# A change to a kernel

A Trainium2 kernel in Tile for eight cores. Each change is traced through the code before it is run; then its result is given, and at the end why.

## The inputs

From the reference program:

~~~python
D_MODEL = 1024
BATCH = 1
SEQ = 512
DEPTH = 1
N_HEADS = 8
HEAD_DIM = 64
ATTN_WIDTH = N_HEADS * HEAD_DIM
MOBA_BLOCK = 256
MOBA_TOPK = 3
Q_CHUNK = 128
SSM_GROUP = 16
SSM_GROUPS = 32
SSM_WIDTH = SSM_GROUP * SSM_GROUPS
SSM_STATE = 64
DT_MIN = 1e-3
DT_MAX = 1e-1
D_FF = 2816
EPS = 1e-6
IN_WIDTH = 3 * ATTN_WIDTH + SSM_WIDTH + 2 * D_MODEL
SPLIT_POINTS = (ATTN_WIDTH, 2 * ATTN_WIDTH, 3 * ATTN_WIDTH, 3 * ATTN_WIDTH + SSM_WIDTH,
                3 * ATTN_WIDTH + SSM_WIDTH + D_MODEL)
kernel_name = "hybrid_moba_s5_macaron"
_drawn_inputs = setup_float32
def setup_float32(seed: int = 0) -> dict:
    key = jax.random.key(0)
    ks = jax.random.split(key, 32)
    L = DEPTH
    f32 = jnp.float32
    def w(k, shape, fan_in):
        return jax.random.normal(k, shape, f32) * fan_in ** -0.5
    def gain(k, shape):
        return 1.0 + 0.02 * jax.random.normal(k, shape, f32)
    n = jnp.arange(SSM_STATE, dtype=f32)
    lam_re = -0.5 + 0.01 * jax.random.normal(ks[10], (L, SSM_GROUPS, SSM_STATE), f32)
    lam_im = math.pi * n + 0.01 * jax.random.normal(ks[11], (L, SSM_GROUPS, SSM_STATE), f32)
    log_dt = jax.random.uniform(ks[12], (L, SSM_GROUPS), f32, math.log(DT_MIN), math.log(DT_MAX))
    return {
        "x": jax.random.normal(ks[0], (BATCH, SEQ, D_MODEL), f32),
        "ffn1_norm": gain(ks[1], (L, D_MODEL)),
        "ffn1_w_gate": w(ks[2], (L, D_MODEL, D_FF), D_MODEL),
        "ffn1_w_up": w(ks[3], (L, D_MODEL, D_FF), D_MODEL),
        "ffn1_w_down": w(ks[4], (L, D_FF, D_MODEL), D_FF),
        "mix_norm": gain(ks[5], (L, D_MODEL)),
        "w_in": w(ks[6], (L, D_MODEL, IN_WIDTH), D_MODEL),
        "w_attn_up": w(ks[7], (L, ATTN_WIDTH, D_MODEL), ATTN_WIDTH),
        "ssm_lambda_re": lam_re,
        "ssm_lambda_im": lam_im,
        "ssm_log_dt": log_dt,
        "ssm_b_re": w(ks[13], (L, SSM_GROUPS, SSM_STATE, SSM_GROUP), 2 * SSM_GROUP),
        "ssm_b_im": w(ks[14], (L, SSM_GROUPS, SSM_STATE, SSM_GROUP), 2 * SSM_GROUP),
        "ssm_c_re": w(ks[15], (L, SSM_GROUPS, SSM_GROUP, SSM_STATE), 2 * SSM_STATE),
        "ssm_c_im": w(ks[16], (L, SSM_GROUPS, SSM_GROUP, SSM_STATE), 2 * SSM_STATE),
        "ssm_d": jax.random.normal(ks[17], (L, SSM_WIDTH), f32),
        "w_ssm_glu": w(ks[18], (L, SSM_WIDTH, 2 * D_MODEL), SSM_WIDTH),
        "w_out": w(ks[19], (L, D_MODEL, D_MODEL), D_MODEL),
        "ffn2_norm": gain(ks[20], (L, D_MODEL)),
        "ffn2_w_gate": w(ks[21], (L, D_MODEL, D_FF), D_MODEL),
        "ffn2_w_up": w(ks[22], (L, D_MODEL, D_FF), D_MODEL),
        "ffn2_w_down": w(ks[23], (L, D_FF, D_MODEL), D_FF),
        "final_norm": gain(ks[24], (D_MODEL,)),
    }
def setup_float32(seed=0):
    import zlib
    import numpy as np
    out = dict(_drawn_inputs(seed))
    spreads = {}
    factors = {'ffn1_norm': 6.06,
     'mix_norm': 8.0,
     'ssm_lambda_re': 64.0,
     'ssm_lambda_im': 42.76,
     'ssm_log_dt': 44.16,
     'ssm_b_re': 61.216,
     'ssm_b_im': 62.296,
     'ssm_c_re': 60.176,
     'ssm_c_im': 61.352,
     'ffn2_norm': 7.618,
     'final_norm': 8.142}
    for name, (base, spread) in spreads.items():
        noise = np.random.default_rng([zlib.crc32(name.encode()), seed]).standard_normal(out[name].shape)
        drawn = base * np.exp(spread * noise) if base else spread * noise
        out[name] = __import__('jax').numpy.asarray(drawn.astype(out[name].dtype))
    for name, factor in factors.items():
        out[name] = (out[name] * factor).astype(out[name].dtype)
    return out
def setup_inputs():
    return {k: jnp.asarray(v).astype(jnp.bfloat16) for k, v in setup_float32(0).items()}
~~~

## The kernel

This version passes the check below. Parts that the changes do not touch are left out, as marked.

~~~python
import math
import numpy as np
import ml_dtypes
import concourse.bass as bass
from concourse import mybir
from concourse.libnrt import CoreAddress, get_dma_mask_from_physical, logical_to_physical_core_id
ACT = mybir.ActivationFunctionType
ALU = mybir.AluOpType
AX = mybir.AxisListType
BF = mybir.dt.bfloat16
F32 = mybir.dt.float32
FH = mybir.dt.float16
XS = 1.0 / 16.0
AS = 1.0 / 32.0
GROUPS = [list(range(8))]
ALL8 = ("core_a", "core_b", "hbm")
EPS = 1e-6
FT = (128, 128, 96)
FO = (0, 128, 256)
PB = (0, 1, 6, 7)
def input_shard_spec():
    return {
# ... lines 23 to 37 left out
def kernel(tc, ins, outs):
# ... lines 39 to 59 left out
    with tc.tile_pool(name="wp", bufs=1) as wp, tc.tile_pool(name="sp", bufs=1) as sp, tc.tile_pool(
        name="wk", bufs=2
    ) as wk, tc.tile_pool(name="ps", bufs=1, space=bass.MemoryType.PSUM) as pp, tc.manual_schedule(
        engines={mybir.EngineType.PE, mybir.EngineType.DVE, mybir.EngineType.Activation, mybir.EngineType.SP}
    ):
        turn = [0, 0]
        def bank(n, shape, dtype=F32):
            return pp.tile(shape, dtype, name=f"bk{n}", tag=f"bk{n}")
        def psum(shape, dtype=F32):
            turn[0] += 1
            return bank((turn[0] - 1) % 6, shape, dtype)
        def psum2(shape, dtype=F32):
            turn[1] += 1
            return bank(6 + (turn[1] - 1) % 2, shape, dtype)
        I32 = mybir.dt.int32
        def rsqrt(o, v, shape, name):
            b = wk.tile(shape, I32, name=name + "b")
            yield nc.vector.tensor_scalar(b[:], v.bitcast(I32), 1, None, op0=ALU.logical_shift_right)
            yield nc.vector.tensor_scalar(o.bitcast(I32), b[:], -1.0, 1597463007.0, op0=ALU.mult, op1=ALU.add)
            a = wk.tile(shape, F32, name=name + "a")
            for _ in range(2):
                yield nc.vector.tensor_tensor(a[:], o, o, op=ALU.mult)
                yield nc.vector.scalar_tensor_tensor(a[:], a[:], -0.5, v, op0=ALU.mult, op1=ALU.mult)
                yield nc.vector.scalar_tensor_tensor(o, a[:], 1.5, o, op0=ALU.add, op1=ALU.mult)
        def interleave(*chains):
            live = [iter(c) for c in chains]
            while live:
                for c in list(live):
                    if next(c, live) is live:
                        live.remove(c)
        gn1_row = sp.tile([8, 128], BF, name="gn1_row")
        nc.scalar.dma_start(out=gn1_row[:], in_=ins["ffn1_norm"][0, :].rearrange("(k p) -> k p", p=128))
        zero = sp.tile([128, 512], BF, name="zero")
        nc.vector.memset(zero[:], 0.0)
        def keep_clock(n, ps_):
            for _ in range(n):
                nc.tensor.matmul(ps_[:], zero[:, 0:128], zero[:], start=True, stop=True)
        psz = psum([128, 512])
        keep_clock(5, psz)
        ident_t = sp.tile([128, 128], BF, name="ident_t")
        nc.gpsimd.memset(ident_t[:], 0.0)
        nc.gpsimd.affine_select(
            out=ident_t[:], in_=ident_t[:], compare_op=ALU.not_equal, fill=1.0, base=0, pattern=[[-1, 128]],
            channel_multiplier=1,
        )
        ident = ident_t[:]
        xr = sp.tile([128, 4, 1024], BF, name="xr", tag="t0")
        wg1 = wp.tile([128, 8, 352], BF, name="wg1", tag="wgt")
        wu1 = wp.tile([128, 8, 352], BF, name="wu1", tag="wut")
# ... lines 109 to 117 left out
        cf = sp.tile([128, 329], F32, name="cf")
        nc.sync.dma_start(out=cf[:], in_=cf_d[:, :])
        cbf = sp.tile([128, 384], BF, name="cbf")
        nc.sync.dma_start(out=cbf[:], in_=cbf_d[:, :])
        xo = sp.tile([64, 1024], BF, name="xo")
        nc.sync.dma_start(out=xo[:], in_=ins["x"][0, bass.ds(pid * 64, 64), :])
        wd1 = wp.tile([128, 3, 1024], BF, name="wd1")
        nc.sync.dma_start(out=wd1[:, 0:2, :], in_=ins["ffn1_w_down"][0, 0:256, :].rearrange("(k p) d -> p k d", p=128))
        nc.sync.dma_start(out=wd1[0:96, 2, :], in_=ins["ffn1_w_down"][0, 256:352, :])
        lam = sp.tile([128, 2, 3], BF, name="lam")
        ldv = ins["ssm_log_dt"][0].rearrange("(a b) -> b a", b=2)
        for b in range(2):
            nc.gpsimd.dma_start(out=lam[b * 64:(b + 1) * 64, :, 2:3], in_=ldv[b, :].partition_broadcast(64).unsqueeze(2))
        nc.gpsimd.dma_start(out=lam[:, :, 0:1], in_=ins["ssm_lambda_re"][0].rearrange("(a b) p -> (b p) a", b=2).unsqueeze(2))
        nc.gpsimd.dma_start(out=lam[:, :, 1:2], in_=ins["ssm_lambda_im"][0].rearrange("(a b) p -> (b p) a", b=2).unsqueeze(2))
        mask = cbf[:, 128:256]
        jd = cbf[:, 256:384]
# ... lines 135 to 138 left out
        gn_row = sp.tile([16, 128], BF, name="gn_row")
        for i, n in enumerate(("mix_norm", "ffn2_norm")):
            nc.sync.dma_start(out=gn_row[i * 8:(i + 1) * 8, :], in_=ins[n][0, :].rearrange("(k p) -> k p", p=128))
        warm = sp.tile([1, 8], F32, name="warm")
        nc.vector.memset(warm[:], 0.0)
        def act_table(func):
            nc.scalar.activation(out=warm[:], in_=warm[:], func=func)
        act_table(ACT.Exp)
        bld = sp.tile([128, 2, 2, 16], BF, name="bld")
        for i, n in enumerate(("ssm_b_re", "ssm_b_im")):
            nc.gpsimd.dma_start(out=bld[:, i, :, :], in_=ins[n][0].rearrange("(a b) p h -> (b p) a h", b=2))
        cld = sp.tile([32, 2, 128], BF, name="cld")
        for i, n in enumerate(("ssm_c_re", "ssm_c_im")):
            for a in range(2):
                nc.gpsimd.dma_start(
                    out=cld[a * 16:(a + 1) * 16, i, :].rearrange("h (b p) -> h b p", b=2),
                    in_=ins[n][0, 2 * a:2 * a + 2].rearrange("b h p -> h b p"),
                )
        dld = sp.tile([128, 4], BF, name="dld")
        dv = ins["ssm_d"][0].rearrange("(g h) -> h g", h=16)
        for l in range(8):
            nc.gpsimd.dma_start(out=dld[l * 16:(l + 1) * 16, :], in_=dv)
        wi = wp.tile([128, 8, 512], BF, name="wi")
        wiv = ins["w_in"][0].rearrange("(k p) f -> p k f", p=128)
# ... lines 163 to 168 left out
        qa = sp.tile([66, 512], FH, name="qa")
        ka = sp.tile([66, 512], FH, name="ka")
        nc.sync.dma_start(out=ka[64:66, :], in_=kb_d[bass.ds(pid, 1), 0:2, :].rearrange("o r s -> (o r) s"))
        nc.sync.dma_start(out=qa[64:66, :], in_=kb_d[0, 2:4, :])
        wau = wp.tile([128, 4, 1024], BF, name="wau")
        wgl = wp.tile([128, 4, 2048], BF, name="wgl")
# ... lines 175 to 179 left out
        wo = wp.tile([128, 8, 1024], BF, name="wo")
        wg2 = wp.tile([128, 8, 352], BF, name="wg2", tag="wgt")
        wu2 = wp.tile([128, 8, 352], BF, name="wu2", tag="wut")
        wd2 = wp.tile([128, 3, 1024], BF, name="wd2")
        identh = sp.tile([128, 128], FH, name="identh")
        nc.vector.tensor_copy(identh[:], ident)
        idxs = sp.tile([128, 128], BF, name="idxs")
        nc.vector.tensor_scalar(idxs[:], ident, XS, None, op0=ALU.mult)
        onesm = sp.tile([128, 128], BF, name="onesm")
        nc.vector.memset(onesm[:], 1.0 / 1024.0)
        selb = sp.tile([128, 4, 240], FH, name="selb")
        nc.gpsimd.memset(selb[:], 0.0)
        nc.gpsimd.affine_select(
            out=selb[64:128, :, 112:128], in_=selb[64:128, :, 112:128], compare_op=ALU.not_equal, fill=1.0,
            base=0, pattern=[[-16, 4], [-1, 16]], channel_multiplier=1,
        )
        sel2 = sp.tile([128, 8, 112], FH, name="sel2")
        nc.gpsimd.memset(sel2[:], 0.0)
        nc.gpsimd.affine_select(
            out=sel2[:, :, 48:64], in_=sel2[:, :, 48:64], compare_op=ALU.not_equal, fill=1.0,
            base=0, pattern=[[-16, 8], [-1, 16]], channel_multiplier=1,
        )
        pb = sp.tile([128, 2, 2, 240], FH, name="pb")
        nc.gpsimd.memset(pb[:], 0.0)
        gn = sp.tile([128, 24], F32, name="gn")
        g1x = sp.tile([128, 8], F32, name="g1x")
        ssx = sp.tile([128, 16], F32, name="ssx")
        rsx = sp.tile([128, 4], F32, name="rsx")
        hT = sp.tile([128, 8, 512], FH, name="hT", tag="t2")
        psgu = [psum([128, 512]) for _ in range(4)]
        pst = {}
        def xtrans(k):
            pst[k] = psum2([128, 512], BF)
            for t in range(4):
                nc.tensor.transpose(pst[k][:, t * 128:(t + 1) * 128], xr[:, t, k * 128:(k + 1) * 128], ident)
        def xsquares(q):
            for t in range(4):
                junk = wk.tile([128, 256], BF, name="junk")
                xv = xr[:, t, q * 256:(q + 1) * 256]
                acc = ssx[:, 4 * t + q:4 * t + q + 1]
                if t == 0 or (t == 1 and q < 3):
                    nc.scalar.activation(out=junk[:], in_=xv, func=ACT.Square, accum_out=acc)
                else:
                    nc.vector.scalar_tensor_tensor(junk[:], xv, 1.0, xv, op0=ALU.mult, op1=ALU.mult, accum_out=acc)
        def xquarter(q):
            for k in (2 * q, 2 * q + 1):
                xtrans(k)
            if q == 0:
                psg = psum([128, 8], BF)
                nc.tensor.transpose(psg[:], gn1_row[:], ident[0:8, 0:8])
                nc.vector.tensor_scalar(g1x[:], psg[:], XS, None, op0=ALU.mult)
            else:
                xsquares(q)
            k = 2 * q
            if q < 3:
                nc.vector.tensor_scalar(hT[:, k, :], pst[k][:], g1x[:, k:k + 1], None, op0=ALU.mult)
            else:
                nc.scalar.activation(out=hT[:, k, :], in_=pst[k][:], func=ACT.Copy, scale=g1x[:, k:k + 1])
            k += 1
# ... lines 239 to 241 left out
        def gu1(q, fs):
            for f in fs:
                for k in (2 * q, 2 * q + 1):
                    for i, w in enumerate((wg1, wu1)):
                        nc.tensor.matmul(
                            psgu[2 * f + i][0:FT[f], :], w[:, k, FO[f]:FO[f] + FT[f]], hT[:, k, :],
                            start=(k == 0), stop=(k == 7),
                        )
        lamf = sp.tile([128, 2, 3], F32, name="lamf")
        lr = lamf[:, :, 0]
        li = lamf[:, :, 1]
        dt = sp.tile([128, 2], F32, name="dt")
# ... lines 254 to 263 left out
        msx = sp.tile([128, 4], F32, name="msx")
        def rms0():
            yield nc.vector.tensor_reduce(
                out=msx[:], in_=ssx[:].rearrange("p (t h) -> p t h", h=4), axis=AX.X, op=ALU.add
            )
            yield nc.vector.tensor_scalar(
                msx[:], msx[:], XS * XS / 1024.0, EPS * XS * XS, op0=ALU.mult, op1=ALU.add
            )
            yield from rsqrt(rsx[:], msx[:], [128, 4], "rx")
        lrdt = sp.tile([128, 2], F32, name="lrdt")
        th = sp.tile([128, 2], F32, name="th")
        MAGIC = 12582912.0
        C1 = 6.28125
        C2 = 2 * math.pi - C1
        PI = 3.1415925
        def reduce_angle(ang, shape, name):
            n = wk.tile(shape, F32, name=name + "n")
            yield nc.vector.tensor_scalar(n[:], ang, 1.0 / (2 * math.pi), MAGIC, op0=ALU.mult, op1=ALU.add)
            yield nc.vector.tensor_scalar(n[:], n[:], -MAGIC, None, op0=ALU.add)
            yield nc.vector.scalar_tensor_tensor(ang, n[:], -C1, ang, op0=ALU.mult, op1=ALU.add)
            yield nc.vector.scalar_tensor_tensor(ang, n[:], -C2, ang, op0=ALU.mult, op1=ALU.add)
        sines = []
        def sincos(ang, shape, sin_out, cos_out, name):
            m = wk.tile(shape, F32, name=name + "m")
            m2 = wk.tile(shape, F32, name=name + "m2")
            yield nc.vector.tensor_scalar(m[:], ang, math.pi / 2, -2 * math.pi, op0=ALU.is_gt, op1=ALU.mult)
            yield nc.vector.tensor_scalar(m2[:], ang, PI, -PI, op0=ALU.min, op1=ALU.max)
            yield nc.vector.scalar_tensor_tensor(m[:], ang, math.pi / 2, m[:], op0=ALU.add, op1=ALU.add)
            yield nc.vector.tensor_scalar(m[:], m[:], PI, -PI, op0=ALU.min, op1=ALU.max)
            sines.append((sin_out, m2))
            sines.append((cos_out, m))
        def emit_sines():
            while sines:
                o, m = sines.pop(0)
                nc.scalar.activation(out=o, in_=m[:], func=ACT.Sin)
        sh9 = [128, 2, 9]
        mg = sp.tile(sh9, F32, name="mg")
        ph = sp.tile(sh9, F32, name="ph")
        den = sp.tile([128, 2], F32, name="den")
        tq = sp.tile([128, 2], F32, name="tq")
        ar = sp.tile(sh9, F32, name="ar")
        ai = sp.tile(sh9, F32, name="ai")
        rs0 = sp.tile([128, 512], F32, name="rs0")
        sh64 = [128, 2, 64]
        an64 = sp.tile(sh64, F32, name="an64")
        cosT = sp.tile(sh64, F32, name="cosT")
        sinT = sp.tile(sh64, F32, name="sinT")
        jb = jramp.unsqueeze(1).to_broadcast(sh9)
        def poles():
            yield nc.vector.tensor_tensor(den[:], lr, lr, op=ALU.mult)
            yield nc.vector.tensor_tensor(tq[:], li, li, op=ALU.mult)
            yield nc.vector.tensor_tensor(den[:], den[:], tq[:], op=ALU.add)
            yield nc.vector.tensor_tensor(th[:], li, dt[:], op=ALU.mult)
            yield nc.vector.tensor_tensor(lrdt[:], lr, dt[:], op=ALU.mult)
            yield nc.vector.tensor_tensor(ph[:], th[:].unsqueeze(2).to_broadcast(sh9), jb, op=ALU.mult)
            yield nc.vector.tensor_tensor(mg[:], lrdt[:].unsqueeze(2).to_broadcast(sh9), jb, op=ALU.mult)
            nc.scalar.activation(out=mg[:], in_=mg[:], func=ACT.Exp)
            act_table(ACT.Silu)
            yield nc.vector.reciprocal(den[:], den[:])
            yield from reduce_angle(ph[:], sh9, "r9")
            yield from sincos(ph[:], sh9, ai[:], ar[:], "s9")
        def phases():
            yield nc.vector.tensor_tensor(
                an64[:], ph[:, :, 8:9].to_broadcast(sh64), cramp.unsqueeze(1).to_broadcast(sh64), op=ALU.mult
            )
            yield from reduce_angle(an64[:], sh64, "r64")
            yield from sincos(an64[:], sh64, sinT[:], cosT[:], "s64")
        interleave(rms0(), poles())
        emit_sines()
        rsh = sp.tile([128, 4], FH, name="rsh")
        nc.vector.tensor_copy(rsh[:], rsx[:])
        psrb = psum([128, 512])
        for t in range(4):
            nc.tensor.matmul(
                psrb[:, t * 128:(t + 1) * 128], rsh[:, t:t + 1].to_broadcast([128, 128]), identh[:], start=True, stop=True
            )
        nc.scalar.copy(out=rs0[:], in_=psrb[:])
        gu1(3, (1,))
        def tail(wg, wu, rhs, pa, pb_):
            for k in range(8):
                for i, w in enumerate((wg, wu)):
                    for h in range(2):
                        nc.tensor.matmul(
                            pa[h * 64:h * 64 + 64, i, :], w[:, k, 256:320], rhs(k, h, 2),
                            start=(k == 0 and i == 0), stop=(k == 7), skip_group_check=True,
                        )
            for k in range(8):
                for i, w in enumerate((wg, wu)):
                    for q in range(4):
                        nc.tensor.matmul(
                            pb_[q * 32:q * 32 + 32, i, :], w[:, k, 320:352], rhs(k, q, 4),
                            start=(k == 0 and i == 0), stop=(k == 7), skip_group_check=True,
                        )
        rst = sp.tile([128, 384], F32, name="rst")
        def tail_scales(rs):
            for h in range(2):
                r = slice(h * 64, h * 64 + 64)
                nc.gpsimd.tensor_copy(rst[r, 0:256], rs[r, h * 256:h * 256 + 256])
            for q in range(4):
                r = slice(q * 32, q * 32 + 32)
                nc.gpsimd.tensor_copy(rst[r, 256:384], rs[r, q * 128:q * 128 + 128])
        def tail_glu(pa, pb_, o):
            for p, c0, n, parts in ((pa, 0, 256, 2), (pb_, 256, 128, 4)):
                r = rst[:, c0:c0 + n]
                tg = wk.tile([128, 512], F32, name="tg")
                nc.vector.tensor_tensor(tg[:, 0:n], p[:, 0, :], r, op=ALU.mult)
                sg = wk.tile([128, 512], FH, name="sg")
                nc.scalar.activation(out=sg[:, 0:n], in_=tg[:, 0:n], func=ACT.Silu)
                tu = wk.tile([128, 512], FH, name="tu", tag="tu")
                nc.vector.scalar_tensor_tensor(tu[:, 0:n], p[:, 1, :], AS, r, op0=ALU.mult, op1=ALU.mult)
                w = 128 // parts
                for i in range(parts):
                    src = slice(i * w, i * w + w)
                    dst = slice(0, 64) if parts == 2 else slice(64, 96)
                    nc.vector.tensor_tensor(
                        o(None, dst, i, parts), o(sg[:, 0:n], src, i, parts), o(tu[:, 0:n], src, i, parts), op=ALU.mult
                    )
        tail_scales(rs0)
        pta, ptb = psum2([128, 2, 256]), psum2([128, 2, 128])
        tail(wg1, wu1, lambda k, i, n: hT[:, k, i * 512 // n:(i + 1) * 512 // n], pta, ptb)
        act1 = sp.tile([128, 3, 512], FH, name="act1")
        def glu(n, pg, pu, rs, o):
            tg = wk.tile([128, 512], F32, name="tg")
            nc.vector.tensor_tensor(tg[0:n, :], pg[0:n, :], rs[0:n, :], op=ALU.mult)
            sg = wk.tile([128, 512], FH, name="sg")
            nc.scalar.activation(out=sg[0:n, :], in_=tg[0:n, :], func=ACT.Silu)
            tu = wk.tile([128, 512], FH, name="tu", tag="tu")
            nc.vector.scalar_tensor_tensor(tu[0:n, :], pu[0:n, :], AS, rs[0:n, :], op0=ALU.mult, op1=ALU.mult)
            return lambda: nc.vector.tensor_tensor(o(0), o(sg), o(tu), op=ALU.mult)
        nc.gpsimd.tensor_tensor(ar[:], ar[:], mg[:], op=ALU.mult)
        nc.gpsimd.tensor_tensor(ai[:], ai[:], mg[:], op=ALU.mult)
        nr = sp.tile([128, 2], F32, name="nr")
        t3 = sp.tile([128, 2], F32, name="t3")
        fr = sp.tile([128, 2], F32, name="fr")
        fi = sp.tile([128, 2], F32, name="fi")
        nc.gpsimd.tensor_scalar(nr[:], ar[:, :, 1], -1.0, None, op0=ALU.add)
        nc.gpsimd.tensor_tensor(fr[:], nr[:], lr, op=ALU.mult)
        nc.gpsimd.tensor_tensor(tq[:], ai[:, :, 1], li, op=ALU.mult)
        nc.gpsimd.tensor_tensor(fi[:], ai[:, :, 1], lr, op=ALU.mult)
        nc.gpsimd.tensor_tensor(t3[:], nr[:], li, op=ALU.mult)
        nc.gpsimd.tensor_tensor(fr[:], fr[:], tq[:], op=ALU.add)
        nc.gpsimd.tensor_tensor(fi[:], fi[:], t3[:], op=ALU.subtract)
        nc.gpsimd.tensor_tensor(fr[:], fr[:], den[:], op=ALU.mult)
        nc.gpsimd.tensor_tensor(fi[:], fi[:], den[:], op=ALU.mult)
        def run(chain):
            interleave(chain)
        def cmul(V, o_r, o_i, xr_, xi_, yr_, yi_, shape, name, neg=None):
            a1 = sp.tile(shape, F32, name="cm1" + name, tag="cm1" + name)
            a2 = sp.tile(shape, F32, name="cm2" + name, tag="cm2" + name)
            yield V.tensor_tensor(a1[:], xr_, yr_, op=ALU.mult)
            yield V.tensor_tensor(a2[:], xi_, yi_, op=ALU.mult)
            yield V.tensor_tensor(o_r, a1[:], a2[:], op=ALU.subtract)
            a3 = sp.tile(shape, F32, name="cm3" + name, tag="cm3" + name)
            a4 = sp.tile(shape, F32, name="cm4" + name, tag="cm4" + name)
            yr_, yi_ = neg or (yr_, yi_)
            yield V.tensor_tensor(a3[:], xr_, yi_, op=ALU.mult)
            yield V.tensor_tensor(a4[:], xi_, yr_, op=ALU.mult)
            yield V.tensor_tensor(o_i, a3[:], a4[:], op=ALU.add)
        bb = sp.tile([128, 2, 2, 16], F32, name="bb")
        sh16 = [128, 2, 16]
        run(cmul(
            nc.gpsimd, bb[:, 0], bb[:, 1], fr[:].unsqueeze(2).to_broadcast(sh16), fi[:].unsqueeze(2).to_broadcast(sh16),
            bld[:, 0], bld[:, 1], sh16, "bb",
        ))
        for i in range(2):
            nc.gpsimd.tensor_copy(pb[:, :, i, 112:128], bb[:, i])
        fin_ = []
        for f in range(2):
            fin_.append(glu(128, psgu[2 * f], psgu[2 * f + 1], rs0, lambda v, f=f: act1[:, f, :] if v == 0 else v[:]))
        for q in fin_:
            q()
        tail_glu(pta, ptb, lambda v, r, i, n: act1[r, 2, i * 512 // n:(i + 1) * 512 // n] if v is None else v[r, :])
        psg2 = psum([128, 16], BF)
        nc.tensor.transpose(psg2[:], gn_row[:], ident[0:16, 0:16])
        nc.scalar.copy(out=gn[:, 8:24], in_=psg2[:])
        psc = psum([128, 2, 32], BF)
        for i in range(2):
            nc.tensor.transpose(psc[:, i, :], cld[:, i, :], ident[0:32, 0:32])
        cc_ = sp.tile([128, 2, 2, 16], F32, name="cc_")
        nc.scalar.copy(out=cc_[:].rearrange("p i a h -> p (i a h)"), in_=psc[:].rearrange("p i x -> p (i x)"))
        ccn = sp.tile([128, 2, 2, 16], F32, name="ccn")
        nc.scalar.mul(ccn[:], cc_[:], -1.0)
        pso = psum([128, 8, 64], BF)
        for k in range(8):
            nc.tensor.transpose(pso[:, k, :], xo[:, k * 128:(k + 1) * 128], ident[0:64, 0:64])
        xoT = sp.tile([128, 8, 64], BF, name="xoT")
        nc.scalar.copy(out=xoT[:], in_=pso[:])
        dec = sp.tile([128, 2, 2, 64], F32, name="dec")
        for a in range(2):
            nc.vector.tensor_copy(dec[:, a], mg[:, a:a + 1, 8:9].to_broadcast([128, 2, 64]))
        nc.vector.memset(dec[:, :, :, 0:1], 0.0)
        ab = [sp.tile([128, 2, 8, 16], FH, name=f"ab{a}") for a in range(2)]
        ca = [sp.tile([128, 2, 9, 16], FH, name=f"ca{a}") for a in range(2)]
        s8 = [128, 8, 16]
        s9 = [128, 9, 16]
        def ab_chain(V, a):
            return cmul(
                V, ab[a][:, 0], ab[a][:, 1],
                ar[:, a, 0:8].unsqueeze(2).to_broadcast(s8), ai[:, a, 0:8].unsqueeze(2).to_broadcast(s8),
                bb[:, 0, a].unsqueeze(1).to_broadcast(s8), bb[:, 1, a].unsqueeze(1).to_broadcast(s8), s8, "ab",
            )
        def ca_chain(a):
            return cmul(
                nc.vector, ca[a][:, 0], ca[a][:, 1],
                ar[:, a, :].unsqueeze(2).to_broadcast(s9), ai[:, a, :].unsqueeze(2).to_broadcast(s9),
                cc_[:, 0, a].unsqueeze(1).to_broadcast(s9), cc_[:, 1, a].unsqueeze(1).to_broadcast(s9), s9, f"ca{a}",
                neg=(ccn[:, 0, a].unsqueeze(1).to_broadcast(s9), ccn[:, 1, a].unsqueeze(1).to_broadcast(s9)),
            )
        for a in range(2):
            run(ab_chain(nc.gpsimd, a))
        interleave(ca_chain(0), phases())
        interleave(ca_chain(1))
        ys1 = [sp.tile([128, 8, 128], FH, name=f"ys1_{i}", tag=f"ys{i}") for i in range(4)]
        yr1 = [sp.tile([128, 8, 128], FH, name=f"yr1_{i}", tag=f"yr{i}") for i in range(4)]
        x1s = sp.tile([128, 8, 64], FH, name="x1s")
        x1g = [sp.tile([128, 128], FH, name=f"x1g_{i}") for i in range(4)]
        x1T = sp.tile([128, 4, 8, 128], FH, name="x1T", tag="t1")
        rs1 = sp.tile([128, 64], FH, name="rs1")
        rsa = sp.tile([128, 8, 64], FH, name="rsa")
        for hf in range(2):
            psd = [(psum2 if hf == 1 and dl < 2 else psum)([128, 512]) for dl in range(4)]
            for fs in (((0, 1), (2,)), ((0, 1, 2),))[hf]:
                for dl in range(4):
                    d0 = (hf * 4 + dl) * 128
                    for f in fs:
                        nc.tensor.matmul(
                            psd[dl][:], wd1[0:FT[f], f, d0:d0 + 128], act1[0:FT[f], f, :], start=(f == 0), stop=(f == 2)
                        )
            for dl in range(4):
                o = ys1[hf * 2 + dl // 2][:, :, (dl % 2) * 64:(dl % 2 + 1) * 64]
                i_ = psd[dl][:].rearrange("p (s r) -> p s r", s=8)
                if hf == 1 and dl == 2:
                    nc.vector.tensor_copy(o, i_)
                else:
                    nc.scalar.copy(out=o, in_=i_)
            if hf == 1:
                emit_sines()
                act_table(ACT.Sqrt)
        dcol = sp.tile([128, 4], F32, name="dcol")
        jdh = sp.tile([128, 128], FH, name="jdh")
        diagd = sp.tile([128, 4, 128], FH, name="diagd")
        nc.vector.tensor_copy(dcol[:], dld[:])
        nc.vector.tensor_copy(jdh[:], jd)
        def make_diagd(a):
            for g in (2 * a, 2 * a + 1):
                nc.vector.tensor_scalar(diagd[:, g, :], ident, dcol[:, g:g + 1], None, op0=ALU.mult)
        make_diagd(0)
        with tc.collective(replica_groups=GROUPS, shared_outs=[y[:] for y in yr1] + [x1T[:], rsa[:]], sems=9) as cc:
            for pc in range(4):
                inc = cc.remote_dma_broadcast_einops(
                    yr1[pc][:], ys1[pc][:], remote_sem=cc.sems[pc], rearrange="R p S f -> S p R f"
                )
                cc.wait_inc(cc.sems[pc], inc, acquire=[yr1[pc][:]])
            win = sp.tile([128, 2, 2, 128], FH, name="win")
            tsb = sp.tile([128, 4, 128], FH, name="tsb")
            def win_mats():
                psw = bank(7, [128, 4, 128], FH)
                for a in range(2):
                    for i in range(2):
                        nc.tensor.transpose(psw[:, a * 2 + i, :], ab[a][:, i].rearrange("p j h -> p (j h)"), identh[:])
                return lambda: nc.scalar.copy(
                    out=win[:].rearrange("p a i x -> p (a i x)"), in_=psw[:].rearrange("p y x -> p (y x)")
                )
            def t_mats(a, banks):
                pstt = [bank(n, [128, 128]) for n in banks]
                n = 0
                for l in range(8):
                    w0 = 112 - 16 * (7 - l)
                    for i in range(2):
                        for b in range(2):
                            if n == 0:
                                nc.tensor.matmul(pstt[b][:], diagd[:, 2 * a + b, :], jdh[:], start=True, stop=False)
                            nc.tensor.matmul(
                                pstt[b][:, l * 16:128], pb[b * 64:(b + 1) * 64, a, i, w0:w0 + 128],
                                ca[a][b * 64:(b + 1) * 64, i, 0:8 - l, :].rearrange("p j h -> p (j h)"),
                                start=False, stop=(n == 15),
                            )
                        n += 1
                def evac():
                    for b in range(2):
                        nc.scalar.copy(out=tsb[:, 2 * a + b, :], in_=pstt[b][:])
                return evac
            pss = bank(6, [128, 64])
            sqs = []
            def sqmm(ps_, pc):
                for dl in range(2):
                    nc.tensor.matmul(
                        ps_[:], onesm[:], sqs[pc][:, dl * 64:(dl + 1) * 64], start=(pc == 0 and dl == 0), stop=(pc == 3 and dl == 1)
                    )
            x1v = {}
            def x1sum(pc):
                psx = bank(2 + pc, [128, 128])
                nc.tensor.matmul(
                    psx[:], idxs[:], xoT[:, pc * 2:pc * 2 + 2, :].rearrange("p k r -> p (k r)"), start=True, stop=False
                )
                for r in range(8):
                    nc.tensor.matmul(psx[:], identh[:], yr1[pc][:, r, :], start=False, stop=(r == 7))
                p3 = psx[:].rearrange("p (k r) -> p k r", k=2)
                nc.vector.tensor_tensor(
                    x1g[pc][:].rearrange("p (k r) -> p k r", k=2), p3,
                    gn[:, 8 + pc * 2:10 + pc * 2].unsqueeze(2).to_broadcast([128, 2, 64]), op=ALU.mult,
                )
                sq = sp.tile([128, 128], BF, name=f"sq{pc}")
# ... lines 567 to 583 left out
            def proj(pc, qs):
                for q in qs:
                    c = (1, 0, 2, 3)[q]
                    if pc == 0:
                        psp[q] = bank(PB[q], [128, 512])
                    for dl in range(2):
                        k = pc * 2 + dl
                        nc.tensor.matmul(
                            psp[q][:], wi[:, k, c * 128:(c + 1) * 128], x1T[:, pc, :, dl * 64:(dl + 1) * 64],
                            start=(k == 0), stop=(k == 7),
                        )
# ... lines 595 to 597 left out
            epst = sp.tile([128, 1], F32, name="epst")
            nc.gpsimd.memset(epst[:], EPS * XS * XS)
            ss1 = sp.tile([128, 64], F32, name="ss1")
            nc.scalar.activation(out=ss1[:], in_=pss[:], func=ACT.Sqrt, bias=epst[:])
# ... lines 602 to 613 left out
        gate = sp.tile([1, 224], F32, name="gate")
# ... lines 615 to 621 left out
        vu = sp.tile([128, 512], FH, name="vu")
# ... lines 623 to 625 left out
        gts = [sp.tile([128, 512], FH, name=f"gts{i}") for i in range(2)]
        gtm = [wk.tile([128, 512], FH, name="tu", tag="tu") for _ in range(2)]
        psV = [bank(2 + i, [128, 2, 64]) for i in range(2)]
        for b in range(2):
            for l in range(8):
                for a in range(2):
                    w0 = 112 - 16 * (7 - l)
                    r = slice(64 + 32 * a, 96 + 32 * a)
                    nc.tensor.matmul(
                        psV[a][:, b, :], selb[r, 2 * a + b, w0:w0 + 128], vu[r, l:512:8], start=(l == 0), stop=(l == 7)
                    )
        vsb = sp.tile([128, 4, 64], FH, name="vsb")
        for a in range(2):
            nc.scalar.copy(out=vsb[:, 2 * a:2 * a + 2, :], in_=psV[a][:])
        cats = sp.tile([128, 512], FH, name="cats")
        cata = sp.tile([64, 512], FH, name="cata")
# ... lines 642 to 647 left out
        SB = ((1, 0), (1, 128), (0, 0), (5, 0))
        def scores(t):
            kk = (t + 1) * 128
            if t == 0:
                bk = sb
            else:
                bk = bank(SB[t][0], [128, 512])
            psS[t] = bk[:, SB[t][1]:SB[t][1] + kk]
            nc.tensor.matmul(psS[t], qa[:, t * 128:(t + 1) * 128], ka[:, 0:kk], start=True, stop=False)
            nc.tensor.matmul(psS[t][:, kk - 128:kk], ident, mask, start=False, stop=True)
            return bk
        def rowmax(t, eng=nc.vector):
            kk = (t + 1) * 128
            nm[t] = sp.tile([128, 1], F32, name=f"nm{t}")
            nc.vector.tensor_reduce(out=nm[t][:], in_=psS[t], axis=AX.X, op=ALU.max, negate=True)
        def expo(t):
            kk = (t + 1) * 128
            pt[t] = sp.tile([128, 512], FH, name=f"pt{t}")
            rsum[t] = sp.tile([128, 1], F32, name=f"rsum{t}")
            nc.scalar.activation(out=pt[t][:, 0:kk], in_=psS[t], func=ACT.Exp, bias=nm[t][:], accum_out=rsum[t][:])
        def diag(t, eng=nc.vector):
            dg[t] = sp.tile([128, 128], FH, name=f"dg{t}")
            nc.vector.reciprocal(rsum[t][:], rsum[t][:])
            eng.tensor_scalar(dg[t][:], ident, rsum[t][:], None, op0=ALU.mult)
        ptt = {}
        def ptrans(t, bk, c0=0):
            ptt[t] = bk[:, c0:c0 + (t + 1) * 128]
            for j in range(t + 1):
                nc.tensor.matmul(
                    ptt[t][:, j * 128:(j + 1) * 128], pt[t][:, j * 128:(j + 1) * 128], dg[t][:], start=True, stop=True
                )
        def pevac(t, copy):
            pts[t] = sp.tile([128, 512], FH, name=f"pts{t}")
            copy(out=pts[t][:, 0:(t + 1) * 128], in_=ptt[t])
        def pv(t):
            for j in range(t + 1):
                nc.tensor.matmul(
                    pso2[t // 2][:, t % 2 * 128:(t % 2 + 1) * 128], vs[:, j, :], pts[t][:, j * 128:(j + 1) * 128], start=(j == 0), stop=(j == t)
                )
        gto = sp.tile([128, 2, 8, 64], FH, name="gto")
        cato = sp.tile([128, 2, 4, 64], FH, name="cato")
        def up(ps_, w_, off, i, ms):
            for m in ms:
                for b in range(4):
                    nc.tensor.matmul(
                        ps_[:, m - ms[0], :], w_[:, b, off + m * 128:off + (m + 1) * 128], cato[:, i, b, :],
                        start=(b == 0), stop=(b == 3),
                    )
        sh4 = [128, 2, 2, 64]
        z1 = sp.tile(sh4, FH, name="z1")
        z2 = sp.tile(sh4, FH, name="z2")
        zz = sp.tile(sh4, FH, name="zz")
        gg = sp.tile(sh4, FH, name="gg")
        st = sp.tile(sh4, FH, name="st")
        fl = "p a i c -> p (a i c)"
        cosb = cosT[:].unsqueeze(2).to_broadcast(sh4)
        sinb = sinT[:].unsqueeze(2).to_broadcast(sh4)
        proj(0, (3,))
        psX = bank(4, [128, 2, 2, 64])
        for g in range(4):
            a, b = g // 2, g % 2
            for i in range(2):
                nc.tensor.matmul(
                    psX[b * 64:(b + 1) * 64, a, i, :], win[:, a, i, b * 64:(b + 1) * 64], vsb[:, g, :], start=True, stop=True
                )
        nc.vector.tensor_tensor(z1[:], psX[:], cosb, op=ALU.mult)
# ... lines 714 to 730 left out
        for g in range(4):
            nc.tensor.matmul(
                psY[g % 2][:, g // 2, :], tsb[:, g, :], vsb[:, g, :], start=(g < 2), stop=False, skip_group_check=True
            )
        psv = bank(2, [128, 4, 64], FH)
        for j in range(4):
            nc.tensor.transpose(psv[:, j, :], vu[0:64, j * 128:(j + 1) * 128], identh[0:64, 0:64])
        vs = sp.tile([128, 4, 64], FH, name="vs")
        nc.scalar.copy(out=vs[:], in_=psv[:])
        proj(1, (3,))
        for a in range(2):
            for i in range(2):
                for b in range(2):
                    nc.tensor.matmul(
                        psY[b][:, a, 1:64], ca[a][b * 64:(b + 1) * 64, i, 1:9, :].rearrange("p j h -> p (j h)"),
                        st[b * 64:(b + 1) * 64, a, i, 0:63], start=False, stop=(i == 1), skip_group_check=True,
                    )
        for t in (3, 2, 1, 0):
            rowmax(t)
        yg = sp.tile([128, 4, 64], FH, name="yg")
# ... lines 751 to 755 left out
        for l in range(4):
            for g in range(4):
                for h in range(2):
                    w0 = 48 - 16 * g
                    r = slice(h * 64, h * 64 + 64)
                    nc.tensor.matmul(
                        psU[h][64:128, l, :], sel2[r, h * 4 + l, w0:w0 + 64], yg[r, g, :], start=(g == 0), stop=(g == 3)
                    )
        proj(3, (3,))
        with tc.collective(replica_groups=GROUPS, shared_outs=[gto[:], cato[:]], sems=4) as cc:
            def gate_out(i):
                inc = cc.remote_dma_broadcast_einops(
                    gto[:, i], gts[i][:], remote_sem=cc.sems[i], rearrange="R p (S f) -> S p R f", sizes={"S": 8}
                )
                cc.wait_inc(cc.sems[i], inc, acquire=[gto[:, i]])
            def cat_out(i):
                inc = cc.remote_dma_broadcast_einops(
                    cato[:, i], cats[64:128, :] if i else cata[:], remote_sem=cc.sems[2 + i],
                    rearrange="R (b p) (S f) -> S (R p) b f", sizes={"S": 8, "b": 4},
                )
                cc.wait_inc(cc.sems[2 + i], inc, acquire=[cato[:, i]])
# ... lines 777 to 791 left out
            ptrans(0, pt01, 256)
            pevac(3, nc.scalar.copy)
            pevac(2, nc.scalar.copy)
            pevac(1, nc.vector.tensor_copy)
            pevac(0, nc.vector.tensor_copy)
# ... lines 797 to 802 left out
            nc.vector.tensor_copy(cata[:, 0:256], pso2[0][:])
            nc.scalar.copy(out=cata[:, 256:512], in_=pso2[1][:])
            cat_out(0)
            nc.vector.tensor_tensor(gtm[0][:], psp[2][:], rsaf, op=ALU.mult)
            nc.scalar.activation(out=gts[0][:], in_=gtm[0][:], func=ACT.Tanh, scale=0.5)
            gate_out(0)
        def step(n, src):
            nc.sync.dma_start(out=gate[0:1, 32 * n:32 * n + 32], in_=src.bitcast(F32))
        g2v = ins["ffn2_w_gate"][0].rearrange("(k p) f -> p k f", p=128)
        u2v = ins["ffn2_w_up"][0].rearrange("(k p) f -> p k f", p=128)
        def load2(h):
            nc.sync.dma_start(out=wg2[:, h * 2:h * 2 + 2, :], in_=g2v[:, h * 2:h * 2 + 2, :])
            nc.sync.dma_start(out=wu2[:, h * 2:h * 2 + 2, :], in_=u2v[:, h * 2:h * 2 + 2, :])
# ... lines 816 to 827 left out
        tG = sp.tile([128, 8, 64], FH, name="tG")
        m1 = sp.tile([128, 8, 64], FH, name="m1")
        m2 = sp.tile([128, 8, 64], FH, name="m2")
        mg2 = sp.tile([128, 8, 64], FH, name="mg2")
        psW = [bank(i, [128, 2, 64]) for i in (1, 3, 6, 2)]
        def wout(pc, ks):
            for k in ks:
                for m in range(2):
                    nc.tensor.matmul(
                        psW[pc][:, m, :], wo[:, k, (pc * 2 + m) * 128:(pc * 2 + m + 1) * 128], mg2[:, k, :],
                        start=(k == 0 and m == 0), stop=(k == 7), skip_group_check=True,
                    )
        halves = [(h, slice(h * 4, h * 4 + 4), range(h * 4, h * 4 + 4)) for h in range(2)]
        for h, hs, ms in halves:
            up(psG[h], wgl, 1024, 1, ms)
# ... lines 843 to 857 left out
        x2s = sp.tile([128, 8, 64], FH, name="x2s")
        x2g = [sp.tile([128, 128], FH, name=f"x2g_{i}") for i in range(4)]
        x2T = sp.tile([128, 4, 8, 128], FH, name="x2T", tag="t2")
        rs2 = sp.tile([128, 64], F32, name="rs2")
        rsb = sp.tile([128, 8, 64], F32, name="rsb")
        pss2 = psum2([128, 64])
        sqs = []
        for pc in range(4):
# ... lines 866 to 868 left out
            nc.vector.tensor_tensor(
                x2g[pc][:].rearrange("p (k r) -> p k r", k=2), x2p,
                gn[:, 16 + pc * 2:18 + pc * 2].unsqueeze(2).to_broadcast([128, 2, 64]), op=ALU.mult,
            )
            sq = sp.tile([128, 128], BF, name=f"sqb{pc}")
# ... lines 874 to 876 left out
        rrow = sp.tile([64, 1024], FH, name="rrow")
        resid = sp.tile([128, 2, 256], FH, name="resid")
        psz2 = bank(0, [128, 512])
        keep_clock(2, psz2)
        for k in range(4):
            nc.tensor.transpose(psR[:, k, :], x2s[:, k, :], identh[:])
        keep_clock(1, psz2)
        for k in range(4, 8):
            nc.tensor.transpose(psR[:, k, :], x2s[:, k, :], identh[:])
        for pc in range(4):
            sqmm(pss2, pc)
        ss2 = sp.tile([128, 64], F32, name="ss2")
# ... lines 889 to 903 left out
        fina = sp.tile([128, 2, 8, 256], BF, name="fina", tag="t1")
# ... lines 905 to 907 left out
        def gu2(f, ks):
            for k in ks:
                for i, w in enumerate((wg2, wu2)):
                    nc.tensor.matmul(
                        psgu[2 * f + i][0:FT[f], :], w[:, k, FO[f]:FO[f] + FT[f]],
                        x2T[:, k // 2, :, (k % 2) * 64:(k % 2 + 1) * 64], start=(k == 0), stop=(k == 7),
                    )
# ... lines 915 to 923 left out
        act2 = sp.tile([128, 3, 512], FH, name="act2")
        gu2(0, range(4, 8))
        gu2(1, range(4, 8))
        tail_scales(rsbf)
        tail(wg2, wu2, lambda k, i, n: x2T[:, k // 2, i * 8 // n:(i + 1) * 8 // n, (k % 2) * 64:(k % 2 + 1) * 64], pta, ptb)
        for f in range(2):
            n = FT[f]
            glu(n, psgu[2 * f], psgu[2 * f + 1], rsbf, lambda v: (
                act2[0:n, f, :].rearrange("p (t s i) -> p s t i", t=4, s=8) if v == 0
                else v[0:n, :].rearrange("p (s t i) -> p s t i", s=8, t=4)
            ))()
        tail_glu(pta, ptb, lambda v, r, i, n: (
            act2[r, 2, :].rearrange("p (t s i) -> p s t i", t=4, s=8)[:, i * 8 // n:(i + 1) * 8 // n] if v is None
            else v[r, :].rearrange("p (s t i) -> p s t i", t=4, i=16)
        ))
        gfin = sp.tile([128, 256], BF, name="gfin")
        for j in range(4):
            nc.sync.dma_start(out=gfin[j::4, :], in_=ins["final_norm"][j * 256:(j + 1) * 256].partition_broadcast(32))
        ys2 = [sp.tile([128, 1024], FH, name=f"ys2_{i}", tag=f"ys{i}") for i in range(4)]
        yr2 = sp.tile([128, 2, 8, 256], FH, name="yr2", tag="t0")
        fin = sp.tile([128, 2, 256], BF, name="fin")
        def half(tile, t):
            return tile[(t % 2) * 64:(t % 2) * 64 + 64, t // 2]
        def down(t, fs, psd):
            for f in fs:
                for dh in range(2):
                    nc.tensor.matmul(
                        psd[dh][:], act2[0:FT[f], f, t * 128:(t + 1) * 128], wd2[0:FT[f], f, dh * 512:(dh + 1) * 512],
                        start=(f == 0), stop=(f == 2),
                    )
        def evac(t, psd):
            nc.vector.tensor_copy(ys2[t][:, 0:512], psd[0][:])
            nc.scalar.copy(out=ys2[t][:, 512:1024], in_=psd[1][:])
        pid_all = nc.partition_id()
        act_table(ACT.Sqrt)
        DB = ((3, 6), (0, 1), (2, 4), (5, 7))
# ... lines 960 to 976 left out
        ssf = sp.tile([128, 4], F32, name="ssf")
        msf = sp.tile([128, 4], F32, name="msf")
        rsf = sp.tile([128, 4], F32, name="rsf")
        pieces = ((slice(0, 128), 0), (slice(0, 64), 1), (slice(64, 128), 1))
        psf = [bank(n, [128, 256]) for n in (3, 6, 0)]
        def fin_add(n, rs):
            bs, c = pieces[n]
            for r in rs:
                nc.tensor.matmul(
                    psf[n][bs, :], identh[bs, bs], yr2[bs, c, r, :] if r < 8 else resid[bs, c, :],
                    start=(r == 8), stop=(r == 7),
                )
        def fin_square(n):
            bs, c = pieces[n]
            sqf = wk.tile([128, 256], BF, name="sqf")
            nc.scalar.activation(out=sqf[bs, :], in_=psf[n][bs, :], func=ACT.Square, accum_out=ssf[bs, n:n + 1])
        def fin_norm(n):
            bs, c = pieces[n]
            psn = bank((1, 2, 4)[n], [128, 1])
            nc.tensor.matmul(psn[bs, :], pairm[bs, bs], ssf[bs, n:n + 1], start=True, stop=True)
            nc.scalar.activation(out=msf[bs, n:n + 1], in_=psn[bs, :], func=ACT.Sqrt, bias=epst[bs, :])
            nc.vector.reciprocal(rsf[bs, n:n + 1], msf[bs, n:n + 1])
            nc.vector.scalar_tensor_tensor(
                fin[bs, c, :], psf[n][bs, :], rsf[bs, n:n + 1], gfin[bs, :], op0=ALU.mult, op1=ALU.mult
            )
# ... lines 1002 to 1030 left out
~~~

## The check

Each version is built for the chip and then run in the instruction-level simulator with its race detector on. The run must end, and the outputs must be finite and agree with the reference within bounds. A version can fail by a data race, a semaphore race, a deadlock, NaN or inf, wrong values, a read of memory that it has not written, or a refusal by the build. The simulator fills memory that was never written with NaN and refuses most reads of bytes that still belong to an earlier tile. Tile gives a tile its slot at its first write; tiles of one tag take their slots in the order in which the code first writes them, while other ready work may be reordered; a deadlock over slots is found when the kernel is built.

## Change 1, to the kernel above

~~~diff
--- before.py
+++ after.py
@@ -337,7 +337,16 @@
             nc.tensor.matmul(
                 psrb[:, t * 128:(t + 1) * 128], rsh[:, t:t + 1].to_broadcast([128, 128]), identh[:], start=True, stop=True
             )
+        rst = sp.tile([128, 384], F32, name="rst")
+        psrt = psum([128, 384])
+        for t in range(4):
+            for r, n in ((slice(64 * (t // 2), 64 * (t // 2) + 64), t % 2 * 128), (slice(32 * t, 32 * t + 32), 256)):
+                nc.tensor.matmul(
+                    psrt[r, n:n + 128], rsh[:, t:t + 1].to_broadcast([128, r.stop - r.start]), identh[:], start=True, stop=True,
+                    skip_group_check=True,
+                )
         nc.scalar.copy(out=rs0[:], in_=psrb[:])
+        nc.scalar.copy(out=rst[:], in_=psrt[:])
         gu1(3, (1,))
         def tail(wg, wu, rhs, pa, pb_):
             for k in range(8):
@@ -354,7 +363,6 @@
                             pb_[q * 32:q * 32 + 32, i, :], w[:, k, 320:352], rhs(k, q, 4),
                             start=(k == 0 and i == 0), stop=(k == 7), skip_group_check=True,
                         )
-        rst = sp.tile([128, 384], F32, name="rst")
         def tail_scales(rs):
             for h in range(2):
                 r = slice(h * 64, h * 64 + 64)
@@ -378,7 +386,6 @@
                     nc.vector.tensor_tensor(
                         o(None, dst, i, parts), o(sg[:, 0:n], src, i, parts), o(tu[:, 0:n], src, i, parts), op=ALU.mult
                     )
-        tail_scales(rs0)
         pta, ptb = psum2([128, 2, 256]), psum2([128, 2, 128])
         tail(wg1, wu1, lambda k, i, n: hT[:, k, i * 512 // n:(i + 1) * 512 // n], pta, ptb)
         act1 = sp.tile([128, 3, 512], FH, name="act1")
@@ -460,7 +467,7 @@
             return cmul(
                 V, ab[a][:, 0], ab[a][:, 1],
                 ar[:, a, 0:8].unsqueeze(2).to_broadcast(s8), ai[:, a, 0:8].unsqueeze(2).to_broadcast(s8),
-                bb[:, 0, a].unsqueeze(1).to_broadcast(s8), bb[:, 1, a].unsqueeze(1).to_broadcast(s8), s8, "ab",
+                bb[:, 0, a].unsqueeze(1).to_broadcast(s8), bb[:, 1, a].unsqueeze(1).to_broadcast(s8), s8, f"ca{a}",
             )
         def ca_chain(a):
             return cmul(
@@ -469,10 +476,9 @@
                 cc_[:, 0, a].unsqueeze(1).to_broadcast(s9), cc_[:, 1, a].unsqueeze(1).to_broadcast(s9), s9, f"ca{a}",
                 neg=(ccn[:, 0, a].unsqueeze(1).to_broadcast(s9), ccn[:, 1, a].unsqueeze(1).to_broadcast(s9)),
             )
-        for a in range(2):
-            run(ab_chain(nc.gpsimd, a))
+        run(ab_chain(nc.gpsimd, 0))
         interleave(ca_chain(0), phases())
-        interleave(ca_chain(1))
+        interleave(ca_chain(1), ab_chain(nc.vector, 1))
         ys1 = [sp.tile([128, 8, 128], FH, name=f"ys1_{i}", tag=f"ys{i}") for i in range(4)]
         yr1 = [sp.tile([128, 8, 128], FH, name=f"yr1_{i}", tag=f"yr{i}") for i in range(4)]
         x1s = sp.tile([128, 8, 64], FH, name="x1s")
@@ -492,10 +498,7 @@
             for dl in range(4):
                 o = ys1[hf * 2 + dl // 2][:, :, (dl % 2) * 64:(dl % 2 + 1) * 64]
                 i_ = psd[dl][:].rearrange("p (s r) -> p s r", s=8)
-                if hf == 1 and dl == 2:
-                    nc.vector.tensor_copy(o, i_)
-                else:
-                    nc.scalar.copy(out=o, in_=i_)
+                nc.scalar.copy(out=o, in_=i_)
             if hf == 1:
                 emit_sines()
                 act_table(ACT.Sqrt)
~~~

### Trace

1. The diff, in order.
 - Hunk 1: creates `rst` earlier, takes a new PSUM tile `psrt` from `psum` ([128, 384] fp32, 1536 bytes), adds eight matmuls from `rsh` and `identh` and an ACT copy into `rst`.
 - Hunk 2: removes the later creation of `rst`.
 - Hunk 3: removes `tail_scales(rs0)`, the GpSimd copies that filled `rst` the first time.
 - Hunk 4: `ab_chain` passes `f"ca{a}"` instead of `"ab"` to `cmul`, so its scratch tags are `cm1ca{a}` to `cm4ca{a}`.
 - Hunk 5: `ab_chain` for a=0 stays on GpSimd; for a=1 it moves to VectorE, interleaved with `ca_chain(1)`.
 - Hunk 6: one `ys1` evacuation moves from VectorE to ScalarE.

2. Values in `psrt`. Each t makes two writes:
 - t=0: rows 0:64, columns 0:128; rows 0:32, columns 256:384.
 - t=1: rows 0:64, columns 128:256; rows 32:64, columns 256:384.
 - t=2: rows 64:128, columns 0:128; rows 64:96, columns 256:384.
 - t=3: rows 64:128, columns 128:256; rows 96:128, columns 256:384.

 Together they cover all 128 × 384 elements once. `tail_scales` put `rs[r, h*256:h*256+256]` into rows of half h and `rs[r, q*128:q*128+128]` into quadrant q. The layout matches: half 1 takes t=2 and t=3, quadrant 3 takes t=3.

3. Do the repeated `start=True` flags spoil one another? The Trainium skill's PSUM page says that such a matmul clears written-bits over the bank and the quadrants written, and leaves the data. No column here is accumulated into later, so nothing is lost. Operands are fp16, output is fp32 in one bank, and row starts are 0, 32, 64, 96.

4. Bank of `psrt`. The printed `psum` calls run: `psz` is turn 1, bank 0; `psgu` turns 2 to 5, banks 1 to 4; `psg` turn 6, bank 5; `psrb` turn 7, bank 0; `psrt` turn 8, bank 1. Bank 1 still belongs to `psgu[0]`, which `glu` reads later. Does that block for ever?
 - `psrt` on PE needs `psgu[0]` released. Its only reader is the first VectorE multiply in `glu` for f=0: `tg[0:n, :], pg[0:n, :], rs[0:n, :]`.
 - That multiply needs `rs0`. Its ACT copy comes before the `rst` copy and needs only `psrb`, whose matmuls precede `psrt` on PE.
 - It needs also the f=0 matmuls of `gu1`. Their calls are among left-out lines, before `poles`; the printed remainder is only `gu1(3, (1,))`.
 - Between the `rsh` copy and this multiply, VectorE has no other instruction.

 So the multiply runs, bank 1 frees, `psrt` follows, then the `rst` copy and `gu1(3, (1,))`. PE stalls, with no cycle on the printed lines.

5. Later turns shift by one: `psg2` bank 2, `psc` bank 3, `pso` bank 4. These were `psgu[1]` to `psgu[3]`, all read by both `glu` calls beforehand. The first half of `psd` takes banks 5, 0, 1, 2, whose readers are earlier ACT copies or the early `g1x` read. The second half takes `psum2` twice, then banks 3 and 4, whose readers `cc_` and `xoT` are earlier ACT copies. `psum2` parity is unchanged. No slot is requested ahead of its reader in the engine orders.

6. `rst` before its first read: `tail_glu` reads `rst[:, c0:c0 + n]` at columns 0:256 and 256:384, all written by the new copy. The removed GpSimd copies read only `rs0`. The later `tail_scales(rsbf)` rewrites the same tile after the first `tail_glu`, with Tile tracking the write after read.

7. Scratch tags for a=0. `run(ab_chain(nc.gpsimd, 0))` emits all six instructions under `cm1ca0` to `cm4ca0`. Then `ca_chain(0)` on VectorE uses the same tags. Its first write of `cm1ca0` waits for the GpSimd subtract, which depends on nothing in `ca_chain(0)`. The shapes differ, 128 against 144 elements per partition, and the slot takes the maximum. This costs overlap only.

8. Scratch tags for a=1: `interleave(ca_chain(1), ab_chain(nc.vector, 1))`. Both call `cmul` with name `"ca1"`, so both use `tag="cm1" + name` = `cm1ca1`, from `sp`, which has `bufs=1`. `interleave` takes one step of each chain per round:
 - Round 1: the `ca` chain emits `V.tensor_tensor(a1[:], xr_, yr_, op=ALU.mult)`, taking the only slot of `cm1ca1`. The `ab` chain then emits its own `a1` write, which needs the same slot.
 - Round 2: the `ca` chain writes `a2` (`cm2ca1`), then the `ab` chain its own `a2`.
 - Round 3: the `ca` chain emits `V.tensor_tensor(o_r, a1[:], a2[:], op=ALU.subtract)`, the last reader of its `a1`.

 The `ab` write of round 1 waits for the release of the `ca` tile, which comes only with the `ca` subtract of round 3.

9. Can VectorE run that subtract ahead of the waiting write? Both instructions are on VectorE: `ca_chain` passes `nc.vector`, and the new call does too. The schedule is opened with `tc.manual_schedule(engines={...})`, and the set names `mybir.EngineType.DVE`, so the emitted order is the queue order there. The Trainium skill's PSUM page states that the VectorE queue is strict FIFO. Order: `ca` a1, `ab` a1, `ca` a2, `ab` a2, `ca` subtract. Instruction 2 waits for instruction 5, which stands behind it. That is a cycle. It does not depend on timing.

10. Could a different slot or a rename break the cycle? A tile gets its slot at the first write, which is instruction 2 itself, so late binding does not help. Tag equality is by string: f"ca{a}" with a=1 is `"ca1"` in both functions. Before the change the tags were `cm1ab` and `cm1ca1`, distinct. The middle trip repeats the problem with `cm2ca1`, and the last rounds with `cm3ca1` and `cm4ca1`.

11. Remaining places. The moved evacuation is a ScalarE read of fp32 PSUM into fp16 SBUF, legal and covered by the broadcast's dependency on `ys1`. The inputs of the a=1 chain (`ar`, `ai`, `bb`) are written by GpSimd earlier and start at partition 0 with the outputs.

12. Weighing. The `psrt` values and its borrowed bank close. The cycle on `cm1ca1` in the in-order VectorE stream is certain on every schedule that keeps the written order, and it would be met while the build assigns slots, before any simulated value. The forecast is a deadlock found at build. What remains uncertain is only how strictly the manual order is kept.

Verdict before the run: it deadlocks (chance of passing: 4 in 100).

### Result

The version deadlocked.

~~~text
concourse.bass_interp.DeadlockException: Deadlock detected!
Tile cm1ca1_638 (needed by I-640, InstTensorTensor from kernel.py::420) is waiting for a slot of tag 'cm1ca1' (without tag= or offset=, a tile's tag is its name) of pool 'sp' (bufs=1); all of that tag's slots are held by cm1ca1_635.
If the tiles on a line above must be live at the same time, raise bufs= for their tag or give some of them another tag.
Core 0, ins I-641, InstTensorTensor from kernel.py::421 deadlocked waiting for instruction I-640, InstTensorTensor from kernel.py::420 to start in instruction I-641
Core 0, ins I-642, InstTensorTensor from kernel.py::421 deadlocked waiting for instruction I-641, InstTensorTensor from kernel.py::421 to start in instruction I-642
Core 0, ins I-643, InstTensorTensor from kernel.py::422 deadlocked waiting for instruction I-641, InstTensorTensor from kernel.py::421 to complete in instruction I-643
Core 0, ins I-643, InstTensorTensor from kernel.py::422 deadlocked waiting for instruction I-642, InstTensorTensor from kernel.py::421 to start in instruction I-643
Core 0, ins I-644, InstTensorTensor from kernel.py::422 deadlocked waiting for instruction I-640, InstTensorTensor from kernel.py::420 to complete in instruction I-644
Core 0, ins I-644, InstTensorTensor from kernel.py::422 deadlocked waiting for instruction I-643, InstTensorTensor from kernel.py::422 to start in instruction I-644
Core 0, ins I-647, InstTensorTensor from kernel.py::426 deadlocked waiting for instruction I-644, InstTensorTensor from kernel.py::422 to start in instruction I-647
Core 0, ins I-650, InstTensorTensor from kernel.py::426 deadlocked waiting for instruction I-647, InstTensorTensor from kernel.py::426 to start in instruction I-650
Core 0, ins I-651, InstTensorTensor from kernel.py::427 
~~~

## Trying a fix

Steps 8 and 9 found it. I-640 is the second chain's `a1` write, refused the `cm1ca1` slot held by cm1ca1_635; I-643 is the first chain's subtract, queued behind it. The two chains interleaved need different tags; crossing the names supplies them and keeps the sharing.

~~~diff
--- before.py
+++ after.py
@@ -468,5 +468,5 @@
                 V, ab[a][:, 0], ab[a][:, 1],
                 ar[:, a, 0:8].unsqueeze(2).to_broadcast(s8), ai[:, a, 0:8].unsqueeze(2).to_broadcast(s8),
-                bb[:, 0, a].unsqueeze(1).to_broadcast(s8), bb[:, 1, a].unsqueeze(1).to_broadcast(s8), s8, f"ca{a}",
+                bb[:, 0, a].unsqueeze(1).to_broadcast(s8), bb[:, 1, a].unsqueeze(1).to_broadcast(s8), s8, f"ca{1 - a}",
             )
         def ca_chain(a):
~~~

The a=0 chain on GpSimd now uses the `ca1` tags and finishes before `ca_chain(1)` needs them; the a=1 chain takes the `ca0` tags, whose readers in `ca_chain(0)` stand earlier on VectorE. No tag or byte is added. VectorE had passed both `glu` calls, so `psrt` is likely sound. The remaining risk is a later `psum` call among left-out lines, whose bank shifted by one. Chance of passing: 84 in 100.

The patched version passed the check.

The pass confirms that crossed scratch names let the two chains run interleaved on VectorE; the patched version was not run on a chip. It cures the fault for the check and gives up no part of the change. It moves one wait: `ca_chain(1)` now shares tags with the GpSimd chain, where `ca_chain(0)` did. The try's doubt about a left-out `psum` call was a guess, and the pass shows no fault there.

## Why change 1 failed

Pool `sp` has `bufs=1`, so one tag holds one live tile, and `manual_schedule` names DVE, so VectorE keeps its written order. Two chains interleaved there step by step, as here, therefore need different scratch tags or, as the message puts it, a raised `bufs=` for their tag. Before the change `ab_chain` passed `"ab"`, which no `ca_chain` name equals, and both of its runs stood on GpSimd, ahead of either `ca_chain`.

On a chip. The build stops while the instructions are being ordered, so no program exists and nothing reaches a chip.

The trace in hindsight. Steps 8 and 9 decided it: the shared scratch tag, and the written order in which "Instruction 2 waits for instruction 5".

Step 4 rested on left-out lines for the f=0 matmuls of `gu1`, and the bank turns of steps 4 and 5 assume that no left-out line calls `psum`. The patched version keeps `psrt`, the earlier `rst`, the move of the a=1 chain to VectorE and the all-ScalarE evacuation. Its pass shows that together they bring no fault the check finds, though it does not show the bank numbers themselves. Step 7's sharing is not in the patched version: there the a=0 chain holds the tags that `ca_chain(1)` takes next. Step 12's doubt about the manual order is settled by the message.

To carry over. When two chains are interleaved on one engine whose order is kept, compare the tags of their scratch tiles after substituting the index. With `bufs=1`, a tag that both use blocks if the first write of the tile that takes the slot second stands before the last use of the tile that holds it.
